# A change to a kernel

A Trainium2 kernel in raw Bass. Each change is traced through the code before it is run; then its result is given, and at the end why.

## The inputs

From the reference program:

~~~python
D_MODEL = 1024
BATCH = 1
SEQ = 256
DEPTH = 2
DEC_BATCH = 8
DEC_SEQ = 8
PAST_LEN = 2048
PAGE_SIZE = 128
N_MEM = 256
D_A = 512
K_A = 31
D_B = 1024
K_B = 4
H_B = 8
BW_B = D_B // H_B
LRU_C = 8.0
D_C = 512
H_C = 4
DH_C = D_C // H_C
N_BRANCH = 3
D_IN = 2 * D_A + 2 * D_B + D_C + N_BRANCH * D_MODEL
SPLITS = (2 * D_A, 2 * D_A + D_B, 2 * D_A + 2 * D_B, 2 * D_A + 2 * D_B + D_C)
D_FF = 2816
N_EXPERTS = 8
TOP_K = 2
D_FF_E = 2816
N_DENSE = (DEPTH + 1) // 2
N_MOE = DEPTH // 2
ALPHA = (2.0 * DEPTH) ** 0.25
BETA = (8.0 * DEPTH) ** -0.25
LN_EPS = 1e-5
kernel_name = 'hybrid_conv_rglru_memxattn_decoder_step'
~~~

The reference program's inputs, by name, type and shape:

~~~text
x_prompt: float32 [1, 256, 1024]
x_sample: float32 [8, 8, 1024]
state_conv_a: float32 [2, 8, 30, 512]
state_conv_b: float32 [2, 8, 3, 1024]
state_rglru: float32 [2, 8, 1024]
cache_mem_k: float32 [2, 8, 256, 4, 128]
cache_mem_v: float32 [2, 8, 256, 4, 128]
mem_prompt: float32 [1, 256, 1024]
w_in: float32 [2, 1024, 6656]
b_in: float32 [2, 6656]
w_conv_a: float32 [2, 31, 512]
b_conv_a: float32 [2, 512]
ln_a_g: float32 [2, 512]
ln_a_b: float32 [2, 512]
w_a_out: float32 [2, 512, 1024]
w_conv_b: float32 [2, 4, 1024]
b_conv_b: float32 [2, 1024]
w_rg_a: float32 [2, 8, 128, 128]
b_rg_a: float32 [2, 1024]
w_rg_x: float32 [2, 8, 128, 128]
b_rg_x: float32 [2, 1024]
lru_lambda: float32 [2, 1024]
w_b_out: float32 [2, 1024, 1024]
w_mem_kv: float32 [2, 1024, 1024]
w_c_out: float32 [2, 512, 1024]
w_mix_out: float32 [2, 1024, 1024]
ln1_g: float32 [2, 1024]
ln1_b: float32 [2, 1024]
w_ff_gate: float32 [1, 1024, 2816]
w_ff_up: float32 [1, 1024, 2816]
w_ff_down: float32 [1, 2816, 1024]
w_router: float32 [1, 1024, 8]
b_router: float32 [1, 8]
w_e_gate: float32 [1, 8, 1024, 2816]
w_e_up: float32 [1, 8, 1024, 2816]
w_e_down: float32 [1, 8, 2816, 1024]
ln2_g: float32 [2, 1024]
ln2_b: float32 [2, 1024]
~~~

## The kernel

This version passes the check below. Parts that the changes do not touch are left out, as marked.

~~~python
from contextlib import ExitStack
import concourse.bass as bass
from concourse import mybir
F32 = mybir.dt.float32
F32R = mybir.dt.float32r
I32 = mybir.dt.int32
U32 = mybir.dt.uint32
ALU = mybir.AluOpType
ACT = mybir.ActivationFunctionType
AX = mybir.AxisListType
P = 128
DEPTH = 2
D = 1024
KT = D // P
SEQ, DEC, DSEQ = 256, 8, 8
NSAMP = DEC * DSEQ
T = SEQ + NSAMP
TOK = [0, 128, T - 128]
DUP = 64
N_MEM = 256
D_A, K_A = 512, 31
D_B, K_B = 1024, 4
D_C, H_C = 512, 4
JA, JB, JC = D_A // P, D_B // P, D_C // P
# ... lines 25 to 33 left out
QSCALE = float(P) ** -0.5
LN_STEPS = len(TOK)
HIST = 1 + JB + 2 + JA
SLOTS = 6
E_SLOTS = 11
SPLITS = 3
AHEAD = 2
UNIT = 1024
# ... lines 42 to 48 stand in the diff
LEN_A = K_A - 1 + SEQ + DEC * SEG_A
LEN_B = K_B - 1 + SEQ + DEC * SEG_B
_c = 0
COL = {}
for _name, _n in (("b_in", D_IN // P), ("w_conv_a", JA * K_A), ("b_conv_a", JA), ("ln_a_g", JA), ("ln_a_b", JA),
# ... lines 54 to 60 left out
NJ = len(CHUNKS)
# ... lines 62 to 66 left out
NPOS = len(POSITIONS)
# ... lines 68 to 70 left out
MID = 3 * len(CHUNKS[0])
# ... lines 72 to 89 left out
ZA_U, ZA_G, ZB, ZG, ZQ, ZM = 0, JA, 2 * JA, 2 * JA + JB, 2 * JA + 2 * JB, 2 * JA + 2 * JB + JC
class Tile:
    def __init__(self, bank, use):
        self.bank, self.use, self.done = bank, use, None
class Plan:
# ... lines 95 to 97 left out
        self.next_bank = 0
        self.uses = [0] * BANKS
        self.unit_done = []
        self.unit_of = {}
        self.split = {}
    def tile(self, *key, bank=None):
        if bank is None:
            bank = self.next_bank
            self.next_bank = (bank + 1) % BANKS
        self.tiles[key] = Tile(bank, self.uses[bank])
        self.uses[bank] += 1
    def step(self, closes=(), unit=None, split=False):
        self.steps += 1
        for key in closes:
            if key not in self.tiles:
                self.tile(*key)
            self.tiles[key].done = self.steps
        if unit is not None:
            self.unit_of[unit] = len(self.unit_done)
            if split:
                self.split[len(self.unit_done)] = len(self.split)
            self.unit_done.append(self.steps)
# ... lines 120 to 127 left out
    def raw_unit(self, *key):
        self.unit_of[key] = len(self.unit_done)
        self.unit_done.append(self.steps)
def make_plan():
    p = Plan()
    for l in range(DEPTH):
        for n in range(2 * JA):
            p.step([(l, "za", n)], (l, "za", n), split=True)
        p.raw_unit(l, "mem", 0)
        p.raw_unit(l, "mem", 1)
        for n in range(JC):
            p.step([(l, "q", n)], (l, "q", n), split=True)
        for n in range(H_C):
            p.step([(l, "k", n)], (l, "k", n), split=True)
        for m in range(2):
# ... lines 143 to 155 stand in the diff
            p.step([(l, "pt", n)])
        for h in range(H_C):
# ... lines 158 to 164 stand in the diff
        for br, y in BRANCHES:
            for n in range(KT):
# ... lines 167 to 172 stand in the diff
                if y == "yb":
                    p.step([(l, y, n)], (l, y, n), split=True)
                elif n % 2 == 0:
                    p.step([(l, y, n)])
                    p.step([(l, y, n + 1)], (l, y, n // 2), split=True)
            if br == 2:
                for n in range(2 * JB):
                    p.step([(l, "rg", n)], (l, "rg", n // JB) if n % JB == JB - 1 else None)
        p.rows(l, "mix", KT)
        for k in range(KT):
            p.step([(l, "xt", k)])
# ... lines 184 to 196 left out
def trunk(nc, x0, x0T, chan, rows, hist, stream, router_w, router_b, experts,
          y, o_a, o_b, o_h, o_k, o_v):
    plan = make_plan()
    n_units = plan.loop_unit
    assert stream.shape[0] == n_units
    with ExitStack() as ctx:
# ... lines 203 to 217 left out
        ring = sb("ring", [P, SLOTS + 2 * SPLITS, UNIT])
        wh = place("wh", [P, SPLITS, UNIT], ring_at + 4 * UNIT * SLOTS, F32R)
        wl = place("wl", [P, SPLITS, UNIT], ring_at + 4 * UNIT * (SLOTS + SPLITS), F32R)
# ... lines 221 to 229 left out
        ones = sb("ones", [P, P])
# ... lines 231 to 235 left out
        stat = sb("stat", [P, 50])
# ... lines 237 to 254 left out
        def cut(n, a=None):
# ... lines 256 to 273 left out
        zb, w_b = blocks_of(v, JB, LEN_B), blocks_of(v, JB, T)
        v, sal = share(JA * T, ("sal", JA, T))
        sg = blocks_of(v, JA, T)
        v, sah = share(JA * T, ("sah", JA, T))
        ca = blocks_of(v, JA, T)
        cb = cut(JB * T, JB)
        v, oTl = share(JC * T, ("oTl", JC, T))
        qT, part = blocks_of(v, JC, T), blocks_of(v, 2, T)
        v = cut(DEC * P + H_C * N_MEM + 2 * D_C)
        qpad = blocks_of(v, DEC, P)
        kT = blocks_of(v[:, DEC * P:], H_C, N_MEM)
# ... lines 285 to 287 left out
        pp, mg = blocks_of(v, 10, N_MEM), blocks_of(v, KT, T)
# ... lines 289 to 349 left out
        slot_full = [sem(f"slot_full{s}") for s in range(SLOTS)]
# ... lines 351 to 363 left out
        evac = [sem(f"evac{b}") for b in range(BANKS)]
# ... lines 365 to 372 left out
        hi_done, lo_done = sem("hi_done"), sem("lo_done")
# ... lines 374 to 390 left out
        conv_a_tap = sem("conv_a_tap")
        negmax = sem("negmax")
        probs = sem("probs")
        dev_ready = sem("dev_ready")
# ... lines 395 to 404 left out
        def tile_of(*key):
            return plan.tiles[key]
        def bank(*key):
            return psum[:, plan.tiles[key].bank, :]
        mem_units = [plan.unit_of[l, "mem", n] for l in range(DEPTH) for n in range(2)]
        def filled(eng, *key):
            eng.wait_ge(mm_done, plan.tiles[key].done)
        def emptied(eng, *key):
            t = plan.tiles[key]
            eng.wait_ge(evac[t.bank], t.use + 1)
        def frees(ins, *key):
            ins.then_inc(evac[plan.tiles[key].bank], 1)
        def take(eng, *key):
            t = plan.tiles[key]
            if t.use:
                eng.wait_ge(evac[t.bank], t.use)
        def weights(eng, *key):
            u = plan.unit_of[key]
            slot_wait(eng, u)
            return ring[:, u % SLOTS, :]
        def slot_wait(eng, u):
            eng.wait_ge(slot_full[u % SLOTS], 16 * (u // SLOTS + 1))
        def parts(eng, *key):
            q = plan.split[plan.unit_of[key]]
            eng.wait_ge(lo_done, q + 1)
            return wh[:, q % SPLITS, :], wl[:, q % SPLITS, :]
        split_steps = [plan.unit_done[u] for u in plan.split]
        def make_hi(act, u):
            q = plan.split[u]
            slot_wait(act, u)
# ... lines 435 to 444 stand in the diff
                    u < sum(done <= step for done in plan.unit_done) + 2 * AHEAD)
        def samp(v):
            return v.rearrange("p (b t) -> p b t", b=DEC)
        def seg_a(j, k, n):
            return ua[:, j, K_A - 1 + SEQ:LEN_A].rearrange("p (b s) -> p b s", b=DEC)[:, :, k:k + n]
        def seg_b(j, k, n):
            return zb[:, j, K_B - 1 + SEQ:LEN_B].rearrange("p (b s) -> p b s", b=DEC)[:, :, k:k + n]
# ... lines 452 to 454 left out
        def ring_place(m):
            r = RING_ROW[SLOT_OF[m % NPOS]]
            return e_ring[:, (n_units + 2 * r) % SLOTS // 2 if r < SLOTS // 2 else r]
# ... lines 458 to 490 left out
        def _(sp):
            for u in range(n_units):
                if u - SLOTS in plan.split:
                    sp.wait_ge(lo_done, plan.split[u - SLOTS] + 1)
                elif u - SLOTS in mem_units:
                    sp.wait_ge(meml_ready, mem_units.index(u - SLOTS) + 1)
                elif u >= SLOTS:
                    sp.wait_ge(mm_done, plan.unit_done[u - SLOTS])
                sp.dma_start(ring[:, u % SLOTS, :], stream[u]).then_inc(slot_full[u % SLOTS], 16)
# ... lines 500 to 503 left out
            for m in range(LOAD_AHEAD):
# ... lines 505 to 507 left out
                elif r < SLOTS // 2:
                    for u in (n_units - SLOTS + 2 * r, n_units - SLOTS + 2 * r + 1):
                        sp.wait_ge(lo_done, plan.split[u] + 1)
# ... lines 511 to 544 left out
        def _(pool):
            pool.dma_start(cb, x0T).then_inc(xt_in, 16)
            pool.dma_start(par[:], chan.rearrange("l p c -> p l c")).then_inc(par_in, 16)
            pool.memset(ones[:], 1.0).then_inc(const_step, 1)
# ... lines 549 to 554 left out
            pool.wait_ge(const_step, 2)
            pool.affine_select(out=ident[:], in_=ident[:], compare_op=ALU.not_equal, fill=1.0, base=0,
# ... lines 557 to 569 stand in the diff
                    .then_inc(hist_in, 16)
# ... lines 571 to 593 stand in the diff
                    emptied(pool, l, "v", n)
                pool.dma_start(o_k[l], kT).then_inc(kv_out, 16)
# ... lines 596 to 598 left out
                for j in range(JA):
                    pool.tensor_copy(tail_a[:, j, 0, :], ua[:, j, SEQ:SEQ + K_A - 1]).then_inc(tails_ready, 1)
# ... lines 601 to 607 stand in the diff
                    pool.wait_ge(tail_b_out, 16 * l)
                    pool.wait_ge(h_out, 16 * l)
                for j in range(JB):
                    pool.tensor_copy(tail_b[:, j, 0, :], zb[:, j, SEQ:SEQ + K_B - 1]).then_inc(tails_ready, 1)
# ... lines 612 to 624 stand in the diff
                    pool.dma_start(brow, router_b.partition_broadcast(P)).then_inc(router_in, 16)
                pool.wait_ge(x_ready, LN_STEPS * (2 * l + 1))
# ... lines 627 to 664 left out
        def _(act):
            def ident_bias(out, in_, bias):
                return act.activation(out, in_, ACT.Identity, bias=bias)
            queue = list(plan.split)
# ... lines 669 to 675 stand in the diff
            split_for(tile_of(0, "za", 0).done)
            act.wait_ge(spl_ask, 1)
# ... lines 678 to 681 left out
            def made(*key):
                split_for(tile_of(*key).done)
                filled(act, *key)
            for l in range(DEPTH):
                for n in range(JA):
# ... lines 687 to 692 left out
                    frees(act.activation(sg[:, n], bank(l, "za", 2 * n + 1)[:, 0:T], ACT.Sigmoid,
                                         bias=col(l, "b_in", ZA_G + n)), l, "za", 2 * n + 1)
                split_for(tile_of(l, "q", 0).done)
                act.wait_ge(hist_ready, HIST * l + 1 + JB + 2)
                for n in range(JC):
# ... lines 698 to 700 left out
                    frees(ident_bias(qT[:, n], bank(l, "q", n)[:, 0:T], b), l, "q", n)
                for n in range(H_C):
                    made(l, "k", n)
                    frees(act.copy(kT[:, n], bank(l, "k", n)[:, 0:N_MEM]), l, "k", n)
                for n in range(2):
                    made(l, "v", n)
                    frees(act.copy(vm[:, n], bank(l, "v", n)), l, "v", n)
# ... lines 708 to 728 stand in the diff
                                         bias=col(l, "b_in", ZG + n)), l, "zg", n)
                for n in range(H_C + 1):
                    made(l, "pt", n)
                    frees(act.copy(pT[:, n], bank(l, "pt", n)), l, "pt", n)
                def gates_of(br, n, before):
                    made(l, "g", br, n)
                    if before:
                        emptied(act, l, before, n)
                    frees(act.activation(gz[:, n], bank(l, "g", br, n)[:, 0:T], ACT.Sigmoid,
                                         bias=col(l, "b_in", ZM + KT * br + n)), l, "g", br, n)
                split_for(tile_of(l, "g", 2, 0).done)
# ... lines 740 to 748 left out
                split_for(tile_of(l, "yc", 1).done)
# ... lines 750 to 753 left out
                split_for(tile_of(l, "yc", 3).done)
# ... lines 755 to 757 left out
                split_for(tile_of(l, "yc", KT - 1).done)
# ... lines 759 to 764 left out
                act.wait_ge(conv_a_tap, K_A * (l + 1))
# ... lines 766 to 783 left out
                split_for(tile_of(l, "ya", 3).done)
# ... lines 785 to 790 left out
                    split_for(tile_of(l, "yb", n).done)
                    act.wait_ge(mg_ready, KT * l + n + 1)
                    act.copy(mgh[:, n], mg[:, n]).then_inc(mgh_ready, 1)
                split_for(tile_of(l, "mix", 0).done)
                layer_norm_std(act, 2 * l)
                if l % 2 == 0:
                    split_for(tile_of(l, "xt", 0).done)
# ... lines 798 to 813 left out
                    split_for(tile_of(l, "down", 0).done)
# ... lines 815 to 895 left out
        def _(dve):
            steps = [0]
            def link(ins):
                steps[0] += 1
                ins.then_inc(dve_step, 1)
                dve.wait_ge(dve_step, steps[0])
            def mac(out, in0, scalar, in1):
                return dve.scalar_tensor_tensor(out=out, in0=in0, scalar=scalar, in1=in1, op0=ALU.mult, op1=ALU.add)
            def over(v, n):
                return v.unsqueeze(1).to_broadcast([P, n, v.shape[-1]])
            def normalise(n, v):
# ... lines 907 to 912 left out
                for m, t in enumerate(TURN):
                    dve.wait_ge(std_ready, 3 * n + m + 1)
# ... lines 915 to 924 stand in the diff
                        dve.wait_ge(xg_ready, 3 * n + t)
                        dve.tensor_tensor(v[:, t - 1, :], v[:, t - 1, :], lnp[:, 1, :], ALU.add)\
                           .then_inc(x_ready, 1)
                dve.wait_ge(x_ready, 3 * (n + 1))
            def turned_lo(l, name, ln, first):
# ... lines 930 to 933 left out
                for k in range(KT):
                    filled(dve, l, name, k)
                    if k >= 3:
                        dve.wait_ge(xtl_ready, first + k - 2)
                    frees(dve.tensor_scalar(xaff[:, k % 3], bank(l, name, k)[:, 0:T], col(l, ln + "_g", k),
# ... lines 939 to 942 left out
            def residual(l, name):
                for t in TURN:
                    for c in range(2):
                        n = 2 * t + c
                        filled(dve, l, name, n)
                        frees(dve.scalar_tensor_tensor(out=x[:, t, 512 * c:512 * c + 512],
                                                       in0=x[:, t, 512 * c:512 * c + 512], scalar=ALPHA,
                                                       in1=bank(l, name, n), op0=ALU.mult, op1=ALU.add), l, name, n)
                for n in range(6):
                    emptied(dve, l, name, n)
            def hidden_lo(f):
# ... lines 954 to 959 stand in the diff
            dve.memset(eps_c[:], EPS).then_inc(eps_ready, 1)
            dve.wait_ge(par_in, 16)
            lam = par[:, :, COL["lam"]:COL["lam"] + JB]
            link(dve.tensor_scalar(lamw[:, 2], lam, -1.0, None, ALU.mult))
            dve.tensor_tensor(lamw[:, 0], lam, lamw[:, 2], ALU.min).then_inc(spl_ask, 1)
            dve.wait_ge(spl_exp, 1)
            link(dve.tensor_scalar(lamw[:, 0], lamw[:, 1], 2.0, None, ALU.add))
            link(dve.reciprocal(lamw[:, 0], lamw[:, 0]))
            link(dve.tensor_tensor(lamw[:, 0], lamw[:, 0], lamw[:, 1], ALU.mult))
            link(dve.tensor_tensor(lamw[:, 3], lamw[:, 0], lamw[:, 0], ALU.mult))
            link(dve.tensor_scalar(lamw[:, 4], lamw[:, 3], 1.0 / 17, 1.0 / 15, ALU.mult, ALU.add))
            for k in (13, 11, 9, 7, 5, 3, 1):
                link(dve.tensor_tensor(lamw[:, 4], lamw[:, 4], lamw[:, 3], ALU.mult))
# ... lines 973 to 979 left out
            for l in range(DEPTH):
                def conv_b(j0):
                    for j in (j0, j0 + 1):
                        emptied(dve, l, "zb", j)
                    for k in range(K_B):
                        for j in (j0, j0 + 1):
                            w = col(l, "w_conv_b", K_B * j + k)
                            for out, in_ in ((cb[:, j, 0:SEQ], zb[:, j, k:k + SEQ]),
                                             (samp(cb[:, j, SEQ:T]), seg_b(j, k, DSEQ))):
                                if k == 0:
                                    ins = dve.tensor_scalar(out, in_, w, col(l, "b_conv_b", j), ALU.mult, ALU.add)
                                else:
                                    ins = mac(out, in_, w, out)
                        if k < K_B - 1:
                            link(ins)
                        else:
                            ins.then_inc(conv_b_done, 1)
                dve.wait_ge(hist_ready, HIST * (l + 1))
                for j in range(JA):
                    if j == 3:
                        for n, u in enumerate(mem_units[2 * l:2 * l + 2]):
                            dve.wait_ge(memh_ready, 2 * l + n + 1)
                            dve.tensor_tensor(meml[:, 4 * n:4 * n + 4].rearrange("p a b -> p (a b)"),
# ... lines 1003 to 1008 stand in the diff
                    z = bank(l, "za", 2 * j)
                    dve.scalar_tensor_tensor(out=ua[:, j, K_A - 1:K_A - 1 + SEQ], in0=z[:, 0:SEQ], scalar=b,
                                             in1=sg[:, j, 0:SEQ], op0=ALU.add, op1=ALU.mult).then_inc(glu_done, 1)
                    dve.wait_ge(glu_done, 2 * (JA * l + j) + 1)
                    dve.scalar_tensor_tensor(out=seg_a(j, K_A - 1, DSEQ), in0=samp(z[:, SEQ:T]), scalar=b,
                                             in1=samp(sg[:, j, SEQ:T]), op0=ALU.add, op1=ALU.mult)\
                       .then_inc(glu_done, 1)
                    dve.wait_ge(glu_done, 2 * (JA * l + j + 1))
                    frees(dve.tensor_scalar(ca[:, j, 0:SEQ], ua[:, j, 0:SEQ], col(l, "w_conv_a", K_A * j),
                                            col(l, "b_conv_a", j), ALU.mult, ALU.add), l, "za", 2 * j)
# ... lines 1019 to 1058 stand in the diff
                dve.wait_ge(lna_norm, l + 1)
                dve.wait_ge(tail_a_out, 16 * (l + 1))
# ... lines 1061 to 1076 stand in the diff
                def add_gated(br, yk, n, done):
                    filled(dve, l, yk, n)
                    emptied(dve, l, "g", br, n)
# ... lines 1080 to 1115 stand in the diff
                    dve.wait_ge(mg_ready, KT * l + n + 1)
# ... lines 1117 to 1140 stand in the diff
                        frees(dve.tensor_tensor(dh[:, f % 2], bank(l, "u", f)[:, 0:T], dlin[:, f % 2], ALU.mult),
                              l, "u", f)
                        emptied(dve, l, "u", f)
# ... lines 1144 to 1153 stand in the diff
            dve.memset(slot[:], -1.0).then_inc(lg_zero, 1)
            dve.memset(rank[:], 0.0)
            dve.memset(ys_b, 0.0)
# ... lines 1157 to 1162 left out
            filled(dve, "logits")
            for t in range(3):
                ins = dve.tensor_tensor(lg[:, t, :], bank("logits")[:, NE * t:NE * t + NE], brow, ALU.add)
            frees(ins, "logits")
# ... lines 1167 to 1241 left out
            def turn(i, big):
                def gate_chunk(j):
# ... lines 1244 to 1248 left out
                    sg = sg_e if big else h_b
# ... lines 1250 to 1313 left out
            for m, t in enumerate(TURN):
# ... lines 1315 to 1319 left out
                mac(x[:, t, :], outs[:, t, 1, :], gates[:, t, 1:2], x[:, t, :]).then_inc(out_first, 1)
# ... lines 1321 to 1324 left out
        def _(pe):
            def product(out, lhs, rhs, k, n, **kw):
                return pe.matmul(out, lhs, rhs, start=(k == 0), stop=(k == n - 1), **kw)
            def step(ins):
                ins.then_inc(mm_done, 1)
# ... lines 1330 to 1365 left out
            for l in range(DEPTH):
# ... lines 1367 to 1371 left out
                for n in range(H_C):
                    blocks((l, "k", n), memh, meml, N_MEM)
                for c in range(4):
                    h, low = parts(pe, l, "v", c)
                    for m in range(2):
                        if c == 0:
                            take(pe, l, "v", m)
# ... lines 1379 to 1382 left out
                            pe.matmul(out, memh[:, k, ms], low[:, cs], start=False, stop=False)
                            ins = pe.matmul(out, meml[:, k, ms], h[:, cs], start=False, stop=(k == KT - 1))
                    step(ins)
# ... lines 1386 to 1396 stand in the diff
                    if b % 4 == 0:
                        take(pe, l, "ss", b // 4)
                    for h in range(H_C):
# ... lines 1400 to 1405 stand in the diff
                    take(pe, l, "pt", n)
                    pe.wait_ge(probs, 10 * l + 2 * n + 2)
                    for m in range(2):
                        for t in range(2):
                            c = 2 * P * m + P * t
                            ins = pe.transpose(bank(l, "pt", n)[:, c:c + P], pp[:, 2 * n + t, P * m:P * m + P],
                                               ident[:])
                    step(ins)
                for n in range(H_C + 1):
                    emptied(pe, l, "pt", n)
                for m in range(2):
                    emptied(pe, l, "v", m)
                def attend(b):
                    w = weights(pe, l, "cv", b).rearrange("p (m c) -> p m c", m=2)
                    if b == 0:
                        for h in range(H_C):
                            take(pe, l, "o", h)
                            for m in range(2):
                                product(bank(l, "o", h)[:, 0:SEQ], vm[:, m, P * h:P * h + P],
                                        pT[:, h, N_MEM * m:N_MEM * m + SEQ], m, 2)
                    for h in range(H_C):
                        for m in range(2):
                            c = 2 * P * m + 32 * b + DSEQ * h
# ... lines 1429 to 1444 stand in the diff
                        for j in range(JA):
                            ins = product(bank(l, "var", 0)[:, 0:T], ones[:], sg[:, j], j, JA)
                        step(ins)
                    if br == 1:
                        pe.wait_ge(hgl_ready, JB * (l + 1))
                        for n in range(KT):
                            blocks((l, "yb", n), hgh, hgl, T)
                        continue
                    if br == 2:
                        for h in range(H_C):
                            emptied(pe, l, "o", h)
# ... lines 1456 to 1529 left out
            def turn(i, big):
# ... lines 1531 to 1571 left out
                def down(f, at, hidden):
# ... lines 1573 to 1603 left out
                with pe.Fori(0, NJ - 2) as j:
                    at, done = i * NPOS + j * MID, i * NJ + j
                    pe.wait_ge(gated_done, done + 1)
                    into("gate", 1, BANK_G, at, lambda: turn_hidden(4, done + 1))
                    if big:
                        pe.wait_ge(idx_done, i + 2)
                        into_b("gate", 1, BANK_X, at)
                        pe.wait_ge(htl_done, done + 1)
# ... lines 1612 to 1614 left out
                    else:
                        pe.wait_ge(htl_done, done + 1)
# ... lines 1617 to 1652 left out
def _mix_units(a, l):
    import numpy as np
    win = _blocks(a["w_in"][l])
    za = np.stack([win[ZA_U:ZA_U + JA], win[ZA_G:ZA_G + JA]], 1).reshape(2 * JA, P, UNIT)
# ... lines 1657 to 1660 left out
    rg = [a[n][l].transpose(1, 0, 2).reshape(1, P, UNIT) for n in ("w_rg_a", "w_rg_x")]
# ... lines 1662 to 1672 left out
def kernel(**inputs):
# ... lines 1674 to 1700 left out
    ca = r["o_a"].reshape(DEPTH, P, JA, 9, K_A - 1).transpose(0, 3, 4, 2, 1).reshape(DEPTH, 9, K_A - 1, D_A)
# ... lines 1702 to 1708 left out
~~~

## The check

Each version is built for the chip and then run in the instruction-level simulator with its race detector on. The run must end, and the outputs must be finite and agree with the reference within bounds. A version can fail by a data race, a semaphore race, a deadlock, NaN or inf, wrong values, a read of memory that it has not written, or a refusal by the build. The simulator fills memory that was never written with NaN and refuses most reads of bytes that still belong to an earlier tile.

## Change 1, to the kernel above

~~~diff
--- before.py
+++ after.py
@@ -42,7 +42,8 @@
 SBUF_FIRST, SBUF_END = 16512, 229344
 BANKS = 8
 TURN = (2, 0, 1)
-MAX_TAPS, PROBS_TAP = {15: range(0, 4), 16: range(4, 8), 21: [8], 26: [9]}, 29
+MEAN_AFTER = 2
+SCORES = [0, 1, 2, 3, 8, 4, 5, 6, 7, 9]
 BRANCHES = [(2, "yc"), (0, "ya"), (1, "yb")]
 SEG_A = K_A - 1 + DSEQ
 SEG_B = K_B - 1 + DSEQ
@@ -143,13 +144,16 @@
             p.tile(l, "v", m)
         for c in range(4):
             p.step([(l, "v", m) for m in range(2)] if c == 3 else [], (l, "v", c), split=True)
-        for n in range(8):
-            p.step([(l, "ps", n)])
+        turns_of = [(p.next_bank + n) % BANKS for n in range(BANKS)]
+        for n in range(2):
+            p.tile(l, "ss", n, bank=turns_of[n])
         for b in range(DEC):
-            if b % 4 == 0:
-                p.tile(l, "ss", b // 4)
+            p.tile(l, "zb", b, bank=turns_of[2 + 2 * (b % 3)])
+            p.tile(l, "ps", b, bank=turns_of[3 + 2 * (b % 3)])
             p.step([(l, "zb", b)], (l, "zb", b), split=True)
             p.step([(l, "ss", b // 4)] if b % 4 == 3 else [], (l, "ck", b))
+            p.step([(l, "ps", b)])
+        p.next_bank = turns_of[6]
         for n in range(JB):
             p.step([(l, "zg", n)], (l, "zg", n), split=True)
         for n in range(H_C + 1):
@@ -158,7 +162,6 @@
             p.tile(l, "o", h)
         others = [(p.next_bank + n) % BANKS for n in range(4)]
         p.tile(l, "mean", 0, bank=others[0])
-        p.step([(l, "mean", 0)])
         for n in range(KT):
             p.tile(l, "g", 2, n, bank=others[(n + 1) % 4])
         p.tile(l, "var", 0, bank=others[(KT + 1) % 4])
@@ -167,6 +170,8 @@
                 if br == 2:
                     p.step([(l, "o", h) for h in range(H_C)] if n == DEC - 1 else [], (l, "cv", n))
                 p.step([(l, "g", br, n)], (l, "g", br, n), split=True)
+                if (br, n) == (2, MEAN_AFTER):
+                    p.step([(l, "mean", 0)])
             if br == 2:
                 p.step([(l, "var", 0)])
             for n in range(KT):
@@ -435,10 +440,10 @@
             if q >= SPLITS:
                 act.wait_ge(mm_done, split_steps[q - SPLITS])
             act.copy(wh[:, q % SPLITS, :], ring[:, u % SLOTS, :]).then_inc(hi_done, 1)
-        def make_lo(pool, u):
+        def make_lo(dve, u):
             q = plan.split[u]
-            pool.wait_ge(hi_done, q + 1)
-            pool.tensor_tensor(wl[:, q % SPLITS, :], ring[:, u % SLOTS, :], wh[:, q % SPLITS, :].bitcast(F32),
+            dve.wait_ge(hi_done, q + 1)
+            dve.tensor_tensor(wl[:, q % SPLITS, :], ring[:, u % SLOTS, :], wh[:, q % SPLITS, :].bitcast(F32),
                                ALU.subtract).then_inc(lo_done, 1)
         def near(u, step):
             return (plan.split[u] < sum(done <= step for done in split_steps) + AHEAD and
@@ -557,13 +562,8 @@
                                pattern=[[-1, P]], channel_multiplier=1).then_inc(const_ready, 1)
             pool.affine_select(out=upper[:], in_=ones[:], compare_op=ALU.is_gt, fill=0.0, base=0,
                                pattern=[[1, P]], channel_multiplier=-1).then_inc(const_ready, 1)
-            queue = list(plan.split)
-            def split_for(step):
-                while queue and near(queue[0], step):
-                    make_lo(pool, queue.pop(0))
             for l in range(DEPTH):
                 if l:
-                    split_for(tile_of(l - 1, "xt2", KT - 1).done)
                     pool.wait_ge(xn_ready, LN_STEPS * 2 * l)
                 pool.dma_start(small[:], hist[l, :, JA * DEC * (K_A - 1):]).then_inc(hist_small_in, 16)
                 pool.dma_start(gg_flat[:, 0:JA * DEC * (K_A - 1)], hist[l, :, 0:JA * DEC * (K_A - 1)])\
@@ -571,23 +571,18 @@
                 if l == 0:
                     for t, r0 in enumerate(TOK):
                         pool.dma_start(x[:, t, :], x0[r0:r0 + P]).then_inc(x_in, 16)
-                split_for(tile_of(l, "za", 0).done)
                 pool.memset(zb[:, :, 0:K_B - 1], 0.0).then_inc(hist_ready, 1)
                 pool.wait_ge(hist_small_in, 16 * (l + 1))
                 for j in range(JB):
                     pool.tensor_copy(seg_b(j, 0, K_B - 1), hist_b[:, j]).then_inc(hist_ready, 1)
-                split_for(tile_of(l, "za", 1).done)
                 pool.memset(ua[:, :, 0:K_A - 1], 0.0).then_inc(hist_ready, 1)
                 pool.memset(qpad[:], 0.0).then_inc(hist_ready, 1)
-                split_for(tile_of(l, "za", 2).done)
                 pool.wait_ge(hist_in, 16 * (l + 1))
                 for j in range(JA):
                     pool.tensor_copy(seg_a(j, 0, K_A - 1), hist_a[:, j]).then_inc(hist_ready, 1)
-                split_for(tile_of(l, "za", 4).done)
                 if l:
                     pool.wait_ge(x_ready, LN_STEPS * 2 * l)
                 pool.dma_start(lnp[:], rows[l, 0:2].partition_broadcast(P)).then_inc(ln_in, 16)
-                split_for(tile_of(l, "v", 0).done)
                 for n in range(H_C):
                     emptied(pool, l, "k", n)
                 for n in range(2):
@@ -601,7 +596,6 @@
                     pool.tensor_copy(tail_a[:, j, 1:9, :], seg_a(j, DSEQ, K_A - 1)).then_inc(tails_ready, 1)
                 pool.wait_ge(tails_ready, 2 * (JA + JB) * l + 2 * JA)
                 pool.dma_start(o_a[l], sa_flat[:, 0:JA * 9 * (K_A - 1)]).then_inc(tail_a_out, 16)
-                split_for(tile_of(l, "zg", 0).done)
                 for j in range(JB):
                     emptied(pool, l, "zb", j)
                 if l:
@@ -612,13 +606,11 @@
                     pool.tensor_copy(tail_b[:, j, 1:9, :], seg_b(j, DSEQ, K_B - 1)).then_inc(tails_ready, 1)
                 pool.wait_ge(tails_ready, 2 * (JA + JB) * (l + 1))
                 pool.dma_start(o_b[l], tails[:, 0:216]).then_inc(tail_b_out, 16)
-                split_for(tile_of(l, "yb", KT - 1).done)
                 pool.wait_ge(h_ready, l + 1)
                 pool.tensor_copy(tail_h[:, :, 0:1], cb[:, :, SEQ - 1:SEQ]).then_inc(htail_ready, 1)
                 pool.tensor_copy(tail_h[:, :, 1:9], cb[:, :, SEQ + DSEQ - 1:T:DSEQ]).then_inc(htail_ready, 1)
                 pool.wait_ge(htail_ready, 2 * (l + 1))
                 pool.dma_start(o_h[l], tails[:, 216:288]).then_inc(h_out, 16)
-                split_for(tile_of(l, "g", 3).done if l % 2 == 0 else tile_of(l, "xt", KT - 1).done)
                 if l == DEPTH - 1:
                     pool.wait_ge(xn_ready, LN_STEPS * (2 * l + 1))
                     pool.dma_start(wr[:], router_w).then_inc(router_in, 16)
@@ -669,7 +661,8 @@
             def split_for(step):
                 while queue and near(queue[0], step):
                     make_hi(act, queue.pop(0))
-            make_hi(act, queue.pop(0))
+            for _ in range(SPLITS):
+                make_hi(act, queue.pop(0))
             act.wait_ge(xt_in, 16)
             for k in range(KT):
                 act.copy(xTh[:, k], cb[:, k]).then_inc(xth_ready, 1)
@@ -708,21 +701,23 @@
                 def exponentials(n):
                     key = (l, "ps", n) if n < 8 else (l, "ss", n - 8)
                     split_for(tile_of(*key).done)
-                    act.wait_ge(negmax, 10 * l + n + 1)
+                    act.wait_ge(negmax, 10 * l + SCORES.index(n) + 1)
                     frees(act.activation(pp[:, n], bank(*key)[:, 0:N_MEM], ACT.Exp, bias=stat[:, 20 + n:21 + n],
                                          scale=QSCALE, accum_out=stat[:, 30 + n:31 + n]), *key)
-                for n in range(8):
-                    exponentials(n)
                 for n in range(JB):
                     if n == 6:
                         exponentials(8)
+                    if n >= 2:
+                        exponentials(n - 2)
                     made(l, "zb", n)
                     b = col(l, "b_in", ZB + n)
                     ident_bias(zb[:, n, K_B - 1:K_B - 1 + SEQ], bank(l, "zb", n)[:, 0:SEQ], b)
                     frees(ident_bias(seg_b(n, K_B - 1, DSEQ), samp(bank(l, "zb", n)[:, SEQ:T]), b), l, "zb", n)
                 act.wait_ge(hist_ready, HIST * (l + 1))
                 for n in range(JB):
-                    if n == 2:
+                    if n < 2:
+                        exponentials(6 + n)
+                    if n == 3:
                         exponentials(9)
                     made(l, "zg", n)
                     frees(act.activation(gg[:, n], bank(l, "zg", n)[:, 0:T], ACT.Gelu_apprx_tanh,
@@ -915,10 +910,12 @@
                     link(dve.reciprocal(mv[:, t, 2:3], mv[:, t, 2:3]))
                     dve.tensor_scalar(v[:, t, :], v[:, t, :], mv[:, t, 0:1], mv[:, t, 2:3],
                                       ALU.subtract, ALU.mult).then_inc(xn_ready, 1)
-            def gain_bias(n, v):
+            def gain_bias(n, v, ahead=()):
                 dve.wait_ge(xn_ready, 3 * (n + 1))
                 dve.wait_ge(ln_in, 16 * (n + 1))
                 for t in range(4):
+                    if t < len(ahead):
+                        split_at(*ahead[t])
                     if t < 3:
                         dve.tensor_tensor(v[:, t, :], v[:, t, :], lnp[:, 0, :], ALU.mult).then_inc(xg_ready, 1)
                     if t:
@@ -954,6 +951,14 @@
                 dve.wait_ge(dhh_ready, f + 1)
                 dve.tensor_tensor(hTl[:, f], dh[:, f % 2], hTh[:, f].bitcast(F32), ALU.subtract)\
                    .then_inc(dhl_ready, 1)
+            queue = list(plan.split)
+            def split_for(step):
+                while queue and near(queue[0], step):
+                    make_lo(dve, queue.pop(0))
+            def split_at(*key):
+                split_for(tile_of(*key).done)
+            for _ in range(SPLITS):
+                make_lo(dve, queue.pop(0))
             for k in range(KT):
                 dve.wait_ge(xth_ready, k + 1)
                 dve.tensor_tensor(xTl[:, k], cb[:, k], xTh[:, k].bitcast(F32), ALU.subtract).then_inc(xtl_ready, 1)
@@ -1003,6 +1008,7 @@
                                               ring[:, u % SLOTS, :],
                                               memh[:, 4 * n:4 * n + 4].rearrange("p a b -> p (a b)").bitcast(F32),
                                               ALU.subtract).then_inc(meml_ready, 1)
+                    split_at(l, "za", 2 * j + 1)
                     filled(dve, l, "za", 2 * j)
                     emptied(dve, l, "za", 2 * j + 1)
                     b = col(l, "b_in", ZA_U + j)
@@ -1019,40 +1025,58 @@
                     ins = dve.tensor_scalar(samp(ca[:, j, SEQ:T]), seg_a(j, 0, DSEQ), col(l, "w_conv_a", K_A * j),
                                             col(l, "b_conv_a", j), ALU.mult, ALU.add)
                 ins.then_inc(conv_a_tap, 1)
-                for k in range(1, K_A):
-                    if k in MAX_TAPS:
-                        for n in MAX_TAPS[k]:
-                            key = (l, "ps", n) if n < 8 else (l, "ss", n - 8)
-                            filled(dve, *key)
-                            link(dve.reduce_max(stat[:, 10 + n:11 + n], bank(*key)[:, 0:N_MEM], AX.X))
-                            dve.tensor_scalar(stat[:, 20 + n:21 + n], stat[:, 10 + n:11 + n], -QSCALE, None,
-                                              ALU.mult).then_inc(negmax, 1)
-                    if k == PROBS_TAP:
-                        for n in range(2, 10):
-                            emptied(dve, *((l, "ps", n) if n < 8 else (l, "ss", n - 8)))
-                        link(dve.reciprocal(stat[:, 40:50], stat[:, 30:40]))
-                        for n in range(10):
-                            dve.tensor_scalar(pp[:, n], pp[:, n], stat[:, 40 + n:41 + n], None, ALU.mult)\
-                               .then_inc(probs, 1)
+                def tap(k):
                     dve.wait_ge(conv_a_tap, K_A * l + k)
                     for j in range(JA):
                         w = col(l, "w_conv_a", K_A * j + k)
                         mac(ca[:, j, 0:SEQ], ua[:, j, k:k + SEQ], w, ca[:, j, 0:SEQ])
                         ins = mac(samp(ca[:, j, SEQ:T]), seg_a(j, k, DSEQ), w, samp(ca[:, j, SEQ:T]))
                     ins.then_inc(conv_a_tap, 1)
-                conv_b(0)
-                conv_b(2)
-                filled(dve, l, "mean", 0)
-                dve.wait_ge(conv_a_tap, K_A * (l + 1))
-                frees(mac(ca[:], over(bank(l, "mean", 0)[:, 0:T], JA), -1.0 / D_A, ca[:]), l, "mean", 0)
-                emptied(dve, l, "mean", 0)
-                dve.tensor_tensor(sg[:], ca[:], ca[:], ALU.mult).then_inc(dev_ready, 1)
-                conv_b(4)
-                conv_b(6)
+                def largest(n):
+                    key = (l, "ps", n) if n < 8 else (l, "ss", n - 8)
+                    filled(dve, *key)
+                    link(dve.reduce_max(stat[:, 10 + n:11 + n], bank(*key)[:, 0:N_MEM], AX.X))
+                    dve.tensor_scalar(stat[:, 20 + n:21 + n], stat[:, 10 + n:11 + n], -QSCALE, None,
+                                      ALU.mult).then_inc(negmax, 1)
+                def probabilities():
+                    for n in range(2, 10):
+                        emptied(dve, *((l, "ps", n) if n < 8 else (l, "ss", n - 8)))
+                    link(dve.reciprocal(stat[:, 40:50], stat[:, 30:40]))
+                    for n in range(10):
+                        dve.tensor_scalar(pp[:, n], pp[:, n], stat[:, 40 + n:41 + n], None, ALU.mult)\
+                           .then_inc(probs, 1)
+                passed = ([(l, "q", n) for n in range(JC)] + [(l, "k", n) for n in range(H_C)] +
+                          [(l, "v", c) for c in range(4)] + [(l, "zb", n) for n in range(JB)] +
+                          [(l, "zg", n) for n in range(JB)])
+                after = {(l, "zb", n + 1): [n] for n in range(JB - 1)}
+                after[l, "zg", 0] = [7]
+                after[l, "zb", 5] = [8, 4]
+                after[l, "zg", 1] = [9]
+                taps = list(range(1, K_A))
+                for key in passed:
+                    split_for(plan.unit_done[plan.unit_of[key]])
+                    for n in after.get(key, ()):
+                        largest(n)
+                    if key == (l, "zg", 5):
+                        probabilities()
+                    tap(taps.pop(0))
+                for k in taps:
+                    tap(k)
+                for n in range(KT):
+                    split_at(l, "g", 2, n)
+                    if n in (0, 1, 5, 6):
+                        conv_b({0: 0, 1: 2, 5: 4, 6: 6}[n])
+                    if n == MEAN_AFTER + 1:
+                        filled(dve, l, "mean", 0)
+                        dve.wait_ge(conv_a_tap, K_A * (l + 1))
+                        frees(mac(ca[:], over(bank(l, "mean", 0)[:, 0:T], JA), -1.0 / D_A, ca[:]), l, "mean", 0)
+                        emptied(dve, l, "mean", 0)
+                        dve.tensor_tensor(sg[:], ca[:], ca[:], ALU.mult).then_inc(dev_ready, 1)
                 for n in range(H_C):
                     dve.wait_ge(oh_ready, H_C * l + n + 1)
                     frees(dve.tensor_tensor(oTl[:, n], bank(l, "o", n)[:, 0:T], oTh[:, n].bitcast(F32),
                                             ALU.subtract), l, "o", n)
+                split_at(l, "yc", 1)
                 emptied(dve, l, "var", 0)
                 link(dve.reciprocal(dev, dev))
                 dve.tensor_tensor(ca[:], ca[:], over(dev, JA), ALU.mult).then_inc(lna_norm, 1)
@@ -1061,16 +1085,19 @@
                 for j in range(JA):
                     dve.tensor_scalar(sa[:, j], ca[:, j], col(l, "ln_a_g", j), col(l, "ln_a_b", j),
                                       ALU.mult, ALU.add).then_inc(sa_lin, 1)
+                split_at(l, "yc", 3)
                 for j in range(JA):
                     dve.wait_ge(sa_lin, JA * l + j + 1)
                     dve.wait_ge(lna_sig, JA * l + j + 1)
                     dve.tensor_tensor(sa[:, j], sa[:, j], sg[:, j], ALU.mult).then_inc(lna_done, 1)
+                split_at(l, "yc", 5)
                 for j in range(JA):
                     dve.wait_ge(sah_ready, JA * l + j + 1)
                     dve.wait_ge(lna_done, JA * l + j + 1)
                     dve.tensor_tensor(sal[:, j], sa[:, j], sah[:, j].bitcast(F32), ALU.subtract)\
                        .then_inc(sal_ready, 1)
                 for n in range(KT):
+                    split_at(l, "yc", n)
                     filled(dve, l, "yc", n)
                     emptied(dve, l, "g", 2, n)
                     frees(dve.tensor_tensor(mg[:, n], bank(l, "yc", n)[:, 0:T], gz[:, n], ALU.mult), l, "yc", n)
@@ -1080,36 +1107,48 @@
                     frees(dve.tensor_tensor(part[:, n % 2], bank(l, yk, n)[:, 0:T], gz[:, n], ALU.mult), l, yk, n)
                     emptied(dve, l, yk, n)
                     dve.tensor_tensor(mg[:, n], mg[:, n], part[:, n % 2], ALU.add).then_inc(done, 1)
+                split_at(l, "rg", 2 * JB - 1)
                 dve.wait_ge(a_ready, JB * (l + 1))
                 link(dve.tensor_tensor(w_b, aa, aa, ALU.mult))
+                for n in range(4):
+                    split_at(l, "g", 0, n)
                 dve.wait_ge(tanh_done, JB * (l + 1))
                 for half in range(2):
                     h = slice(4 * half, 4 * half + 4)
                     ins = dve.scalar_tensor_tensor(out=rr[:, h], in0=w_b[:, h], scalar=1.0, in1=rr[:, h],
                                                    op0=ALU.add, op1=ALU.mult)
                 ins.then_inc(a2_ready, 1)
+                split_at(l, "g", 0, 4)
                 for n in range(JB):
                     emptied(dve, l, "rg", JB + n)
                 link(dve.tensor_tensor(ig, ig, cb, ALU.mult))
+                split_at(l, "g", 0, 5)
                 dve.wait_ge(root_ready, l + 1)
                 link(dve.tensor_tensor(ig, ig, rr, ALU.mult))
                 first = slice(SEQ, T, DSEQ)
                 link(dve.tensor_tensor(h0[:], h0[:], aa[:, :, first], ALU.mult))
                 link(dve.tensor_tensor(ig[:, :, first], ig[:, :, first], h0[:], ALU.add))
+                split_at(l, "g", 0, 6)
                 dve.memset(aa[:, :, first], 0.0)
                 link(dve.memset(aa[:, :, 0:1], 0.0))
                 dve.tensor_tensor_scan(cb.rearrange("p a b -> p (a b)"), aa.rearrange("p a b -> p (a b)"),
                                        ig_flat, 0.0, ALU.mult, ALU.add).then_inc(h_ready, 1)
                 dve.wait_ge(h_ready, l + 1)
+                split_at(l, "g", 0, 7)
                 for n in range(JB):
                     dve.tensor_tensor(gg[:, n], gg[:, n], cb[:, n], ALU.mult).then_inc(hg_ready, 1)
+                split_at(l, "ya", 1)
+                split_at(l, "ya", 3)
                 for n in range(JB):
                     dve.wait_ge(hgh_ready, JB * l + n + 1)
                     dve.wait_ge(hg_ready, JB * l + n + 1)
                     dve.tensor_tensor(hgl[:, n], gg[:, n], hgh[:, n].bitcast(F32), ALU.subtract)\
                        .then_inc(hgl_ready, 1)
                 for n in range(KT):
+                    split_at(l, "ya", n)
                     add_gated(0, "ya", n, mg_part)
+                for n in range(KT):
+                    split_at(l, "g", 1, n)
                 dve.wait_ge(mg_part, KT * (l + 1))
                 def merged_lo(n):
                     dve.wait_ge(mgh_ready, KT * l + n + 1)
@@ -1117,24 +1156,29 @@
                     dve.tensor_tensor(mgl[:, n], mg[:, n], mgh[:, n].bitcast(F32), ALU.subtract)\
                        .then_inc(mgl_ready, 1)
                 for n in range(KT):
+                    split_at(l, "yb", n)
                     add_gated(1, "yb", n, mg_ready)
                     if n:
                         merged_lo(n - 1)
                 merged_lo(KT - 1)
                 if l == 0:
                     dve.wait_ge(x_in, 16 * len(TOK))
+                split_at(l, "mix", 0)
                 residual(l, "mix")
                 dve.wait_ge(kv_out, 32 * (l + 1))
                 dve.wait_ge(h_out, 16 * (l + 1))
                 normalise(2 * l, x)
                 if l % 2 == 0:
+                    split_at(l, "xt", 0)
                     turned_lo(l, "xt", "ln1", KT)
-                    gain_bias(2 * l, x)
+                    gain_bias(2 * l, x, [(l, "g", 0), (l, "g", 1), (l, "u", 0)])
                     for f in range(FT):
+                        split_at(l, "g", f)
                         dve.wait_ge(dsig_ready, f + 1)
                         frees(dve.tensor_tensor(dlin[:, f % 2], bank(l, "g", f)[:, 0:T], dsig[:, f % 2], ALU.mult),
                               l, "g", f)
                         emptied(dve, l, "g", f)
+                        split_at(l, "u", f)
                         filled(dve, l, "u", f)
                         if f >= 2:
                             dve.wait_ge(dhl_ready, f - 1)
@@ -1144,10 +1188,11 @@
                         if f:
                             hidden_lo(f - 1)
                     hidden_lo(FT - 1)
+                    split_at(l, "down", 0)
                     residual(l, "down")
                     normalise(2 * l + 1, x)
                     turned_lo(l, "xt2", "ln2", 2 * KT)
-                    gain_bias(2 * l + 1, x)
+                    gain_bias(2 * l + 1, x, [(l + 1, "za", n) for n in range(3)])
             for k in range(KT):
                 filled(dve, DEPTH - 1, "xt", k)
             gain_bias(2 * DEPTH - 2, x)
@@ -1386,11 +1431,6 @@
                 for n in range(JC):
                     emptied(pe, l, "q", n)
                     emptied(pe, l, "k", n)
-                for n in range(8):
-                    h, t = n // 2, n % 2
-                    take(pe, l, "ps", n)
-                    step(pe.matmul(bank(l, "ps", n)[:, 0:N_MEM], qT[:, h, P * t:P * t + P], kT[:, h],
-                                   start=True, stop=True))
                 for b in range(DEC):
                     blocks((l, "zb", b), xTh, xTl, T)
                     w = weights(pe, l, "ck", b)
@@ -1400,6 +1440,10 @@
                         ins = product(bank(l, "ss", b // 4)[32 * (b % 4):32 * (b % 4) + 32, 0:N_MEM],
                                       qpad[:, b, 32 * h:32 * h + 32], w[:, N_MEM * h:N_MEM * h + N_MEM], h, H_C)
                     step(ins)
+                    h, t = b // 2, b % 2
+                    take(pe, l, "ps", b)
+                    step(pe.matmul(bank(l, "ps", b)[:, 0:N_MEM], qT[:, h, P * t:P * t + P], kT[:, h],
+                                   start=True, stop=True))
                 for n in range(JB):
                     blocks((l, "zg", n), xTh, xTl, T)
                 for n in range(H_C + 1):
@@ -1429,16 +1473,17 @@
                             ins = product(bank(l, "o", h)[:, SEQ + DSEQ * b:SEQ + DSEQ * b + DSEQ],
                                           w[:, m, P * h:P * h + P], pT[:, H_C, c:c + DSEQ], m, 2)
                     step(ins)
-                pe.wait_ge(conv_a_tap, K_A * (l + 1))
-                take(pe, l, "mean", 0)
-                for j in range(JA):
-                    ins = product(bank(l, "mean", 0)[:, 0:T], ones[:], ca[:, j], j, JA)
-                step(ins)
                 for br, yk in BRANCHES:
                     for n in range(KT):
                         if br == 2:
                             attend(n)
                         blocks((l, "g", br, n), xTh, xTl, T)
+                        if (br, n) == (2, MEAN_AFTER):
+                            pe.wait_ge(conv_a_tap, K_A * (l + 1))
+                            take(pe, l, "mean", 0)
+                            for j in range(JA):
+                                ins = product(bank(l, "mean", 0)[:, 0:T], ones[:], ca[:, j], j, JA)
+                            step(ins)
                     if br == 2:
                         pe.wait_ge(dev_ready, l + 1)
                         take(pe, l, "var", 0)
~~~

### Trace

**Step 1. The hunks.**
- Constants: `MAX_TAPS` and `PROBS_TAP` go; `MEAN_AFTER = 2` and `SCORES` come in.
- Plan: eight banks become two for `ss`, three `zb`/`ps` pairs. Each `b` runs `zb`, `ck`, `ps`. `mean` closes after `g,2,2`.
- `make_lo` moves from pool to dve (`hi_done`, `lo_done`, `wl`); pool loses every `split_for`.
- Act makes three `hi` parts first. Exponentials interleave with `zb` and `zg`, and the `negmax` threshold uses `SCORES.index(n)+1`.
- Dve gains a queue, `split_at` calls, and restructured taps, maxima, probabilities, `conv_b` and mean.
- Pe moves `ps` and the mean product.

**Step 2. Banks of the scores.** `zb b` is at turn 2+2(b%3) and `ps b` at 3+2(b%3).
- `zb` 0,3,6 share turn 2; 1,4,7 turn 4; 2,5 turn 6. `ps` uses 3, 5, 7 alike.
- `p.next_bank = turns_of[6]` puts `zg 0..7` on turns 6,7,0,1,2,3,4,5, after `zb5, ps5, ss0, ss1, zb6, ps6, zb7, ps7`.

Tiles are created in the order pe takes them, so `take` waits for the right `evac` count. Pe's `zb`, `ck`, `ps` order matches the plan's three steps.

**Step 3. Does `negmax` count match both engines?** Dve's `after` gives zb1:[0], zb2:[1], zb3:[2], zb4:[3], zb5:[8,4], zb6:[5], zb7:[6], zg0:[7], zg1:[9], which is the `SCORES` order. Act runs exp 0 at n=2, up to 3 at n=5, 8 then 4 at n=6, 5 at n=7, 6 and 7 at zg0 and zg1, 9 at zg3. Index 8 waits for 10l+5 and index 4 for 10l+6. `link` separates the maximum from its scaling. Each wait names its own increment.

**Step 4. Can the split queue lock dve, act and pe?** `near` with `AHEAD` 2 admits split q up to i+2 at the step of split i. `make_hi` for i+2 waits for `split_steps[i-1]`, so dve at key i needs product i-1 and act at step i or later.
- Start: both make q=0..2 with no `mm_done` wait. At j=0, `split_at(l,"za",1)` makes q=3, needing `za 0`.
- Middle, zb4: act must reach n=4, past exp(2). Dve issued that maximum at zb3. Pe's `zb3` needs `zb0` freed at act's n=0, and `ps3` needs exp(0) at act's n=2.
- zb6: act first needs maxima 8 and 4, both issued at zb5. `ps4` takes the bank of `ps1`, freed at n=3.
- zg0: act needs maximum 6, from zb7. zg1: it needs 7, from zg0. zg4: product `zg3` needs `ss1`, freed by exp(9) at act's zg3, whose maximum came at zg1.

Every dependency points backward, so this stretch makes progress.

**Step 5. Ring space.** At `zb n`, with unit number U, the bound is u < U+5, and `zb n+2` is U+4. Its slot held U-2, `zb n-1`, released by `lo_done`. `ck n+1` (U+3) needs `ck n-2` finished, which pe runs before `zb n-1`. The loads arrive.

**Step 6. Taps and probabilities.** `passed` has 4+4+4+8+8 = 28 keys; `taps` has 30, and two follow. Each tap waits for `K_A * l + k`, ending at 31(l+1). `probabilities` waits for tiles 2 to 9; `ps3` and `ps4` share banks with `ps0` and `ps1`, so their counts cover exp(0) and exp(1) and their sums in `stat`. It runs at zg5, before pe needs `probs` after zg7.

**Step 7. Mean.** `mean` owns others[0]; `g,2,3` is the next tile there. Pe runs mean after `g,2,2`. At n=3, dve's split needs `g,2,2` done, not `g,2,3`; then dve frees mean. Act's `gates_of` calls `split_for` before `filled`, so the needed `hi` is not behind `g,2,3`. `conv_a_tap` has already reached its total. The `ca` update waits for mean, and pe's var waits for `dev_ready`.

**Step 8. Branches.** `split_at(l,"yc",5)` needs a `hi` that act makes at `yc,7`. Its listed product is a `yc` one, and all eight `yc` tiles fit in eight banks after dve frees `o` and act frees var. For `yb n`, act has passed `mg_ready` n, which dve issued one trip earlier. `merged_lo(n-1)` follows the add, as before. Act's lines inside the recurrent gates are left out, so their meeting with the `g,0,n` calls cannot be traced.

**Step 9. `make_lo` on the new engine.** It reads SBUF ring and `wh`, both ordered by `hi_done`, and writes `wl`. The old matmul's read of that slot precedes the `hi` that dve waits for. The operands are SBUF and legal for VectorE. The Trainium skill's VectorE page warns that a same-engine read after write needs a semaphore; `wl` is read only by pe, behind `lo_done`.

**Step 10. Pool's lost waits.** In layer 1 the old `split_for(za,1)` put the `ua` and `qpad` memsets behind product `za 0`, hence behind `xt2`. Now `xn_ready` 6 remains, which follows the down residual but not the `xt2` turning.
- Would those bytes overlap `xaff` or another buffer used in `xt2`? The placing lines are left out.
- Dense products and their hidden reads are finished by then. `lnp` still waits for `x_ready`, tails for `emptied` zb, and `tail_h` for `h_ready`.

No printed line shows an overlap.

**Step 11. Dense and layer edge.** `gain_bias` asks for `za 0..2` of layer 1. The last needs `za 1` done and act at its second `za` pair. `turned_lo` precedes it, so pe has its inputs; printed act lines free the gate without dve's next-layer work. For dense `g 0, g 1, u 0`, the plan and act loop are left out. The third call would lock if act needed `dh` first, which nothing printed shows.

**Step 12. Weighing.** No certain fault was found. Two places stay partly unseen: the pool memsets beside `xt2`, and act's dense and recurrent order. The riskiest printed new access is the exponential of a score in a reused bank; `act.wait_ge(negmax, 10 * l + SCORES.index(n) + 1)` closes it, together with `take`. The forecast is a pass, with deadlock the main alternative.

Verdict before the run: it passes the check (chance of passing: 70 in 100).

### Result

The version passed the check. It also gave the right result on a Trainium2 chip.

## Why change 1 passed

A near version deadlocked:

~~~text
DeadlockException: Deadlock detected!
simulate(): machine quiescent with 25 timeline(s) still parked — deadlock:
  core 0 I-1585: parked on SemWait { wait: SyncWait { sync_type: semaphore, id: 145, ant_name: Some("evac4"), wait_mode: sem_ge_imm, wait_value: Some(4), wait_reg: None }, receive_overhead_ns: 8 }
  core 0 I-174: parked on SemWait { wait: SyncWait { sync_type: semaphore, id: 140, ant_name: Some("mm_done"), wait_mode: sem_ge_imm, wait_value: Some(34), wait_reg: None }, receive_overhead_ns: 0 }
[cut]
~~~

From that version to this one:

~~~diff
--- before.py
+++ after.py
@@ -44,4 +44,5 @@
 TURN = (2, 0, 1)
 MEAN_AFTER = 2
+SCORES = [0, 1, 2, 3, 8, 4, 5, 6, 7, 9]
 BRANCHES = [(2, "yc"), (0, "ya"), (1, "yb")]
 SEG_A = K_A - 1 + DSEQ
@@ -144,10 +145,14 @@
         for c in range(4):
             p.step([(l, "v", m) for m in range(2)] if c == 3 else [], (l, "v", c), split=True)
+        turns_of = [(p.next_bank + n) % BANKS for n in range(BANKS)]
+        for n in range(2):
+            p.tile(l, "ss", n, bank=turns_of[n])
         for b in range(DEC):
-            if b % 4 == 0:
-                p.tile(l, "ss", b // 4)
+            p.tile(l, "zb", b, bank=turns_of[2 + 2 * (b % 3)])
+            p.tile(l, "ps", b, bank=turns_of[3 + 2 * (b % 3)])
             p.step([(l, "zb", b)], (l, "zb", b), split=True)
             p.step([(l, "ss", b // 4)] if b % 4 == 3 else [], (l, "ck", b))
             p.step([(l, "ps", b)])
+        p.next_bank = turns_of[6]
         for n in range(JB):
             p.step([(l, "zg", n)], (l, "zg", n), split=True)
@@ -697,12 +702,12 @@
                     key = (l, "ps", n) if n < 8 else (l, "ss", n - 8)
                     split_for(tile_of(*key).done)
-                    act.wait_ge(negmax, 10 * l + n + 1)
+                    act.wait_ge(negmax, 10 * l + SCORES.index(n) + 1)
                     frees(act.activation(pp[:, n], bank(*key)[:, 0:N_MEM], ACT.Exp, bias=stat[:, 20 + n:21 + n],
                                          scale=QSCALE, accum_out=stat[:, 30 + n:31 + n]), *key)
                 for n in range(JB):
+                    if n == 6:
+                        exponentials(8)
                     if n >= 2:
                         exponentials(n - 2)
-                    if n == 6:
-                        exponentials(8)
                     made(l, "zb", n)
                     b = col(l, "b_in", ZB + n)
@@ -1046,5 +1051,5 @@
                 after = {(l, "zb", n + 1): [n] for n in range(JB - 1)}
                 after[l, "zg", 0] = [7]
-                after[l, "zb", 5] = [4, 8]
+                after[l, "zb", 5] = [8, 4]
                 after[l, "zg", 1] = [9]
                 taps = list(range(1, K_A))
~~~

The place most likely to break is the PSUM bank that `ss 0` holds. It fills over four trips of `b` and is freed only by `exponentials(8)`, at `n == 6`. The near version gave `ss`, `zb` and `ps` banks in rotation: `ss 0`, `zb 0`, `ps 0` through `zb 3` are eight tiles, so the ninth, `ps 3`, took `ss 0`'s bank. `take` then holds pe before `ps 3` until `exponentials(8)`. Act must first evacuate `zb 4`, which pe issues after `ps 3`: a cycle.

The message fits. Counting layer 0's steps, `ps 3` is 32, `zb 4` 33 and `ck 4` 34, so `mm_done` 34 is likely the load that reuses the slot of `ck 4`. In that rotation `zb 4` is the fourth tile of bank 4, so `evac4` at 4 is likely Pool's `emptied(pool, l, "zb", j)`. Pe's own wait is likely in the cut part.

Here `p.tile(l, "ss", n, bank=turns_of[n])` sets two banks apart, and `zb` and `ps` turn over three pairs of others. `ps 3` needs only `ps 0` freed, at act's `n=2`. `ss 0`'s bank next goes to `zg 2`, after act's `n=6`. The rule comes from the code: `take` waits for the bank's previous tile. Moving `exponentials(8)` earlier, alone, is not run.

The trace in hindsight. The deciding steps are 2 and 4: step 2 puts `ss` on turns 0 and 1, away from `zb` and `ps`, and step 4 shows, for the tiles it names, that the bank's previous tile is freed by earlier work. Recounted, one sentence of step 2 is too wide: "Tiles are created in the order pe takes them" holds only within each bank, since `ss 1` is created before `zb 0` but taken after `ps 3`. The order within a bank is all that `take` counts, so the step's conclusion stands. Step 12 names the `negmax` wait and `take`; the fixed `ss` banks that decide the near version stand in step 2. Steps 8, 10 and 11 rested on left-out lines (act's recurrent gates, buffer placing, the dense loop). The pass settles those doubts for the simulator: no deadlock there and no race reported on the moved pool memsets. The chip's right result is a separate observation.

To carry over. When PSUM tiles in a rotation have unequal lifetimes, count the tiles allocated while the longest-lived one is open. If the rotation returns to its bank, check that the evacuation it waits for does not itself need the product being held back.
